# A change to a kernel

A Trainium2 kernel in raw Bass. Each change is traced through the code before it is run; then its result is given, and at the end why.

## The inputs

From the reference program:

~~~python
D_MODEL = 1024
BATCH = 1
SEQ = 512
DEPTH = 1
DEC_BATCH = 8
DEC_SEQ = 8
PAST_LEN = 4096
PAGE_SIZE = 128
N_META = 16
EPS = 1e-6
GLA_HEADS = 4
GLA_DK = 64
GLA_DV = 128
GLA_KW = GLA_HEADS * GLA_DK
GLA_VW = GLA_HEADS * GLA_DV
GLA_RANK = 16
GLA_TAU = 16.0
GLA_CHUNK = 16
SSD_HEADS = 8
SSD_HEADDIM = 64
SSD_INNER = SSD_HEADS * SSD_HEADDIM
SSD_GROUPS = 2
SSD_REP = SSD_HEADS // SSD_GROUPS
SSD_DSTATE = 128
SSD_CONV = 4
SSD_CHUNK = 64
CONV_DIM = SSD_INNER + 2 * SSD_GROUPS * SSD_DSTATE
MIX_WIDTH = GLA_VW + SSD_INNER
PEER_HEADS = 8
PEER_NKEYS = 128
PEER_EXPERTS = PEER_NKEYS * PEER_NKEYS
PEER_QDIM = 128
PEER_TOPK = 16
PEER_BLOCK = 256
IN_SPLITS = (GLA_KW, GLA_KW, GLA_VW, GLA_VW, GLA_RANK, SSD_INNER, CONV_DIM, SSD_HEADS)
IN_WIDTH = GLA_KW + GLA_KW + GLA_VW + GLA_VW + GLA_RANK + SSD_INNER + CONV_DIM + SSD_HEADS
kernel_name = 'hymba_gla_ssd_peer_decoder_step'
~~~

The reference program's inputs, by name, type and shape:

~~~text
x_prompt: float32 [1, 512, 1024]
x_sample: float32 [8, 8, 1024]
state_gla: float32 [1, 8, 4, 64, 128]
state_ssm: float32 [1, 8, 8, 64, 128]
state_conv: float32 [1, 8, 3, 1024]
meta_tokens: float32 [16, 1024]
norm1_w: float32 [1, 1024]
w_in: float32 [1, 1024, 3096]
w_gk2: float32 [1, 16, 256]
b_gk2: float32 [1, 256]
gla_norm_w: float32 [1, 128]
conv_w: float32 [1, 4, 1024]
conv_b: float32 [1, 1024]
dt_bias: float32 [1, 8]
a_log: float32 [1, 8]
d_skip: float32 [1, 8]
ssd_norm_w: float32 [1, 512]
w_out: float32 [1, 1024, 1024]
norm2_w: float32 [1, 1024]
peer_wq: float32 [1, 1024, 1024]
peer_k1: float32 [1, 128, 64]
peer_k2: float32 [1, 128, 64]
peer_u: float32 [1, 16384, 1024]
peer_v: float32 [1, 16384, 1024]
final_norm_w: float32 [1024]
~~~

## The kernel

This version passes the check below. Parts that the changes do not touch are left out, as marked.

~~~python
from contextlib import ExitStack
import numpy as np
import concourse.bass as bass
from concourse import mybir
F32 = mybir.dt.float32
F32R = mybir.dt.float32r
BF16 = mybir.dt.bfloat16
U32 = mybir.dt.uint32
ALU = mybir.AluOpType
ACT = mybir.ActivationFunctionType
AX = mybir.AxisListType
P = 128
D = 1024
KT = D // P
META, SEQ = 16, 512
NPROMPT = META + SEQ
NSEQ, SLEN = 8, 8
T = NPROMPT + NSEQ * SLEN
HALF = T // 2
TILES = 5
EPS = 1e-6
GH, DK, DV = 4, 64, 128
NP = GH // 2
RANK = 16
DT_ROW = 32
C = 16
SH, HD, DS, SG = 8, 64, 128, 2
CONV, CONVD = 4, 1024
CT = CONVD // P
PH, NK, QD, TOPK = 8, 128, 128, 16
# ... lines 31 to 34 left out
TP = T - META
PHALF = TP // 2
TBK = P
TA = TP - TBK
TS = TA // P * P
TO = TA - TS
TB = 16
NBLK = TO // TB
GATE_QUAD = 20
# ... lines 44 to 46 left out
NE = NK
FIRST_QUADS, ROUTE_QUADS = 2, 4
NROW = 8
# ... lines 50 to 54 left out
def rows(i):
    return P if i < TILES - 1 else T - P * (TILES - 1)
def cols(i):
    return slice(P * i, P * i + rows(i))
def peer_rows(i):
    return TBK if i == TILES - 1 else min(P, TA - P * i)
def peer_cols(i):
    a = TA if i == TILES - 1 else P * i
    return slice(a, a + peer_rows(i))
def route_quad(i):
    return 0 if i == 0 else FIRST_QUADS + ROUTE_QUADS * (i - 1)
def u_slot(n):
# ... lines 67 to 75 stand in the diff
        out[name] = (at, at + n)
        at += n
    return out, at
CONST_AT, CONST_N = offsets(CONST_PARTS)
# ... lines 80 to 82 left out
def constants():
    r = np.arange(P)
    seg_b = np.where(r < META, 0, 1 + (r - META) // SLEN)
    chunk_a = r // C
# ... lines 87 to 93 stand in the diff
        "col_a": chunk_a[:, None] == np.arange(P // C)[None, :],
# ... lines 95 to 100 stand in the diff
def bc(ap, axis, n):
    ap = ap.unsqueeze(axis)
    shape = list(ap.shape)
    shape[axis] = n
    return ap.broadcast_to(shape)
def build(nc, d, o):
    base = ExitStack()
    with base:
        def sem(name):
            return base.enter_context(nc.semaphore(name))
        def sb(stack, name, shape, dt=F32):
            return stack.enter_context(nc.sbuf_tensor(name, shape, dt))
        gates_dram = nc.dram_tensor("gates_scratch", (NE, P, TA), F32, kind="Internal").ap()
        hid_dram = nc.dram_tensor("hidden_scratch", (NE, P, TP), F32, kind="Internal").ap()
        h = sb(base, "h", [P, KT, T])
        xc = h
# ... lines 117 to 125 stand in the diff
        gstat = sb(base, "gstat", [P, 2, TILES * GH])
        def cc(name, r=P):
            a, b = CONST_AT[name]
            return cst[0:r, a:b]
# ... lines 130 to 136 stand in the diff
        sg = sb(mix_stack, "sg", [P, 4, T])
        sz = sb(mix_stack, "sz", [P, 4, T])
        row = sb(mix_stack, "row", [1, GH * DK])
        small = sb(mix_stack, "small", [P, KT, DT_ROW + SH])
        wgk = sb(mix_stack, "wgk", [RANK, GH * DK])
        fl = sb(mix_stack, "fl", [DT_ROW + SH, T])
        dt = sb(mix_stack, "dt", [P, 4, TILES * SH])
        dta = sb(mix_stack, "dta", [P, TILES, SH])
        na = sb(mix_stack, "na", [P, SH])
# ... lines 146 to 155 left out
        V = sb(gla, "V", [P, TILES, GH * DV])
# ... lines 157 to 159 left out
        S = sb(gla, "S", [P, 2, NP, DV])
# ... lines 161 to 170 left out
        wv_sb = Ef[:, 0:KT * GH * DV].rearrange("p (k n) -> p k n", k=KT)
# ... lines 172 to 180 left out
        XW = sb(ssd, "XW", [P, 2, SH * HD])
        XWm = sb(ssd, "XWm", [P, 2, SH * HD])
        cum = sb(ssd, "cum", [P, 2, 3, SH])
        H = sb(ssd, "H", [P, 2, SH * HD])
        Hsm = sb(ssd, "Hsm", [P, NSEQ, SH * HD])
# ... lines 186 to 200 left out
        eT = sb(rt, "eT", [P, 3, TO])
# ... lines 202 to 210 left out
        keys = sb(rt2, "keys", [P, NK])
# ... lines 212 to 220 left out
        den = sb(rt2, "den", [P, 2, PH])
# ... lines 222 to 224 left out
        picked = sb(ex, "picked", [P, NROW, D])
# ... lines 226 to 256 stand in the diff
            sem, ["s_zero", "local_done", "s_updated", "inter_done", "o_copied"])
        gsq_ready, gsum_done, gvar_step, g_normed, g_mixed = map(
            sem, ["gsq_ready", "gsum_done", "gvar_step", "g_normed", "g_mixed"])
        x_reloaded, conv_link, conv_done, xc_ready, tr_done, tr_copied = map(
            sem, ["x_reloaded", "conv_link", "conv_done", "xc_ready", "tr_done", "tr_copied"])
        pre_done, ecb_ready, wx_ready, ncum_ready, z_ready, l_exp, m_ready, ct_ready, xw_ready = map(
            sem, ["pre_done", "ecb_ready", "wx_ready", "ncum_ready", "z_ready", "l_exp", "m_ready", "ct_ready", "xw_ready"])
        y_done, y_copied, hloc_done, h_updated, xwm_ready, yz_ready = map(
            sem, ["y_done", "y_copied", "hloc_done", "h_updated", "xwm_ready", "yz_ready"])
        score_done, score_copied, top_sorted, sm_arg, sm_exp, gates_ready = map(
# ... lines 267 to 283 stand in the diff
        def proj_dst_is_dve(n):
# ... lines 285 to 290 left out
        def wait_gates_added(eng):
            for i in range(TS // P):
                eng.wait_ge(gates_added[i], 16 * PH * TOPK)
            eng.wait_ge(gate_stored, 16 * NBLK)
# ... lines 295 to 314 left out
        norm_src = [(h, KT), (mix, 4), (h, KT), (h, KT)]
        norm_base = [0, KT, KT + 4, 2 * KT + 4]
        norm_par = ["norm1", "ssd_w", "norm2", "final"]
# ... lines 318 to 330 stand in the diff
                    sp.wait_ge(proj_done, n - 3)
                sp.dma_start(ring[:, n % 4, :], d["wproj"][n]).then_inc(ring_loaded[n % 4], 16)
            sp.dma_start(hist[:, :, :, :].rearrange("p f b t -> p (f b t)"), d["s_conv"].rearrange("p f b t -> p (f b t)")
                         ).then_inc(hist_loaded, 16)
# ... lines 335 to 353 left out
                load_out(j, 0)
# ... lines 355 to 361 stand in the diff
            for f in range(CT):
# ... lines 363 to 374 left out
            sp.wait_ge(h_updated, TILES + NSEQ)
# ... lines 376 to 382 stand in the diff
                sp.dma_start(ring[:, j, :], d["u"][bass.ds(n, 1), :, :].rearrange("a p n -> p (a n)")
# ... lines 384 to 436 left out
        def _(pe):
            def norm_sum(m, k):
                pe.wait_ge(sq_ready, norm_base[m] + k + 1)
                for y in range(2):
                    mm = pe.matmul(bank[4 + y][:, 0:HALF], ones, sq[:, k % 2, y * HALF:(y + 1) * HALF],
                                   start=(k == 0), stop=(k == norm_src[m][1] - 1))
                mm.then_inc(sq_used, 1)
            def project(n, src, first=0, count=2 * KT, norm=None, at=0, half=HALF):
                if first == 0:
                    pe.wait_ge(ring_loaded[n % 4], 16 * (n // 4 + 1))
                    wait_proj_evacuated(pe, n)
                for m in range(first, first + count):
                    x, k = m // KT, m % KT
                    if norm is not None and x == 0:
                        pe.wait_ge(normed, norm_base[norm] + k + 1)
                    mm = pe.matmul(bank[2 * (n % 2) + x][:, 0:half], ring[:, n % 4, k * P:(k + 1) * P],
# ... lines 453 to 505 stand in the diff
                mm = pe.matmul(out, cc("suf_a" if i < 4 else "suf_b", rows(i))[:, 0:rows(i)], gk[0:rows(i), i, :],
                               start=True, stop=True)
            mm.then_inc(suf_done, 1)
# ... lines 509 to 522 stand in the diff
                    pe.wait_ge(mt_ready, i - 1)
                pe.wait_ge(e_k, u + 1)
                src = E_unit[u % 3][:, 0:rows(i) * C].rearrange("p (t n) -> p t n", t=C)
                for t in range(C):
# ... lines 527 to 529 left out
                    mm = pe.matmul(out, src[:, t, :], cc("head2"), start=True, stop=True)
                mm.then_inc(attn_used, 1)
            project(4, xn)
# ... lines 533 to 539 stand in the diff
                ob = bank[6 + i % 2][:, :].rearrange("p (h t) -> p h t", h=GH)
# ... lines 541 to 547 left out
                for c in range(P // C if i < 4 else SEGS):
# ... lines 549 to 569 left out
                    for p in range(NP):
                        src = Ssm[:, c - 1, p, :] if sample else S[:, n % 2, p, :]
# ... lines 572 to 623 left out
            def to_state(i, c):
# ... lines 625 to 629 left out
                src = XW[0:r, i % 2, :] if i < 4 else XWm[0:r, c % 2, :]
# ... lines 631 to 646 left out
            for i in range(TILES):
# ... lines 648 to 656 left out
                    pe.wait_ge(h_updated, i)
# ... lines 658 to 664 stand in the diff
                    pe.matmul(out, Xd[0:r, i % 2, hh * HD:(hh + 1) * HD], L[0:r, i % 2, hh, 0:r], start=True, stop=(i == 4))
                    if i < 4:
                        mm = pe.matmul(out, H[:, i % 2, hh * HD:(hh + 1) * HD], Ct[:, i % 2, hh, :], start=False, stop=True)
                    else:
                        for c in range(SEGS):
                            a, b = seg_cols(c)
                            src = H[:, i % 2, hh * HD:(hh + 1) * HD] if c == 0 else Hsm[:, c - 1, hh * HD:(hh + 1) * HD]
# ... lines 672 to 714 left out
            def first_scores(hh):
# ... lines 716 to 722 left out
                mm.then_inc(head_scored, 1)
            for n in range(N_FEAT + KT + 1, N_PROJ):
                pe.wait_ge(qlo_ready, n - N_FEAT - KT)
# ... lines 726 to 732 stand in the diff
            first_scores(PH - 1)
            def scores(i):
                if i == 1:
                    pe.wait_ge(head_copied, PH)
# ... lines 737 to 744 left out
            def quad(q, pooled, first=False, gate=None):
                for j in range(4):
# ... lines 747 to 751 left out
                    mm.then_inc(hid_done, 1)
# ... lines 753 to 766 stand in the diff
                    for t in range(4):
                        for z in range(3):
                            mm = pe.matmul(bank[4 + q][:, t * NK:(t + 1) * NK], oneA[:, z, 4 * q + t, :], oneB[:, 4 * q + t, :],
                                           start=(z == 0), stop=(z == 2))
                    mm.then_inc(gate_done, 1)
# ... lines 772 to 781 left out
            for b in range(NBLK):
                quad(GATE_QUAD + 2 * b, False, gate=b)
# ... lines 784 to 820 stand in the diff
# ... lines 821 to 824 left out
            def norm(m, ready):
                src, n = norm_src[m]
                off = 4 if m == 1 else 0
                for k in range(n):
                    ready(k)
                    if k >= 2:
                        act.wait_ge(sq_used, norm_base[m] + k - 1)
                    act.activation(sq[:, k % 2, :], src[:, off + k, :], ACT.Square).then_inc(sq_ready, 1)
# ... lines 833 to 863 stand in the diff
                act.activation(bT[:, p, 512:T], bank[6][:, p * P:p * P + rows(4)], ACT.Copy).then_inc(b_copied, 1)
            act.wait_ge(b_copied, 4)
            act.activation(eb[:, :, :], bT[:, :, :], ACT.Exp).then_inc(eb_ready, 1)
            act.wait_ge(suf_done, 1)
            act.activation(khat[:, 0:2, :], bank[7][:, :].rearrange("p (a b) -> p a b", a=2), ACT.Exp).then_inc(suf_exp, 1)
# ... lines 869 to 1002 left out
            for i in range(TILES):
# ... lines 1004 to 1009 left out
                act.activation(e12[0:r, 2, :, :], e12[0:r, 2, :, :], ACT.Exp).then_inc(sm_exp, 1)
                if i + 1 < TILES:
# ... lines 1012 to 1019 stand in the diff
                quad(GATE_QUAD + 2 * b, gate=b)
                quad(GATE_QUAD + 2 * b + 1)
            with act.Fori(GATE_QUAD + 2 * NBLK, NE // 4 - 1) as q:
                quad(q)
            def split_v(n):
                act.wait_ge(ring_loaded[n % 4], (V_AT + n // 4 + 1) * 16)
                if n >= 4:
                    act.wait_ge(block_done, n - 3)
                act.activation(vsp[:, n % 4, 0, :], ring[:, n % 4, :], ACT.Copy).then_inc(vhi_ready, 1)
            def split_w(n):
                act.wait_ge(gated, n + 1)
# ... lines 1031 to 1036 stand in the diff
                if j == 2:
                    split_w(0)
                    split_w(1)
            split_w(2)
# ... lines 1041 to 1058 stand in the diff
            def link(ins):
# ... lines 1060 to 1109 stand in the diff
            dve.tensor_tensor(dta[:, :, :], dt[:, 0, :].rearrange("p (i h) -> p i h", h=SH), bc(na[:, :], 1, TILES),
                              ALU.mult).then_inc(dt_ready, 1)
# ... lines 1112 to 1143 left out
            dve.wait_ge(suf_done, 1)
# ... lines 1145 to 1147 left out
            dve.wait_ge(eb_ready, 1)
# ... lines 1149 to 1161 stand in the diff
                    mult_k(u + 1)
# ... lines 1163 to 1167 left out
            def conv_step(f, step):
                acc = sq[:, f % 2, :]
                seqs = lambda a: a[:, NPROMPT:T].rearrange("p (b t) -> p b t", b=NSEQ)
                src, acc_s, src_s = h[:, f, :], seqs(acc), seqs(h[:, f, :])
# ... lines 1172 to 1191 left out
            for i in range(TILES):
                for c in range(P // C if i < 4 else SEGS):
# ... lines 1194 to 1205 left out
                    for p in range(NP):
                        src = Ssm[:, c - 1, p, :] if sample else S[:, n % 2, p, :]
# ... lines 1208 to 1336 left out
            for i in range(TILES):
# ... lines 1338 to 1362 left out
                    link(dve.tensor_tensor(pk, bc(rank, 2, TOPK), bc(cc("iota16", r), 1, PH * TOPK), ALU.is_equal))
# ... lines 1364 to 1376 left out
                if i == TILES - 1:
                    dve.tensor_tensor(gate_b[:, :, :], e12[:, 2, :, :], bc(den[:, 1, :], 2, TOPK), ALU.mult)
                    dve.scalar_tensor_tensor(row_index[:, :], e1, float(NK), e2, ALU.mult, ALU.add).then_inc(index_ready, 1)
                    link(dve.scalar_tensor_tensor(w_b[:, :], e2, float(NK), e1, ALU.mult, ALU.add))
                    dve.tensor_scalar(hid_index[:, :], w_b[:, :], float(TP), col, ALU.mult, ALU.add).then_inc(index_ready, 1)
# ... lines 1382 to 1388 stand in the diff
                    link(dve.scalar_tensor_tensor(w_b[0:r, :], e2, float(NK), e1, ALU.mult, ALU.add))
                    dve.tensor_scalar(gate_at[0:r, i, :], w_b[0:r, :], float(TA), col, ALU.mult, ALU.add
# ... lines 1391 to 1397 stand in the diff
                    link(dve.tensor_tensor(eT[:, 2, :], eT[:, 2, :], gparts[:, z, :], ALU.subtract))
            index = bc(cc("iota"), 1, TB)
            for b in range(NBLK):
                own, n = slice(b * TB, (b + 1) * TB), 4 * (GATE_QUAD + 2 * b) - 4
# ... lines 1402 to 1416 left out
                ins.then_inc(one_hot_ready, 1)
                split_u(n + 6)
                split_u(n + 7)
# ... lines 1420 to 1428 stand in the diff
                                  ).then_inc(gated, 1)
# ... lines 1430 to 1454 left out
            for n in range(NE):
# ... lines 1456 to 1459 left out
                while x < NSLOT and x * (NE - SLOT_LAG - 4) <= (n - SLOT_LAG) * NSLOT:
                    add_slot(x)
# ... lines 1462 to 1483 stand in the diff
        def _(pool):
            pool.memset(zero[:, :, :], 0.0).then_inc(zero_ready, 1)
            pool.wait_ge(proj_act, 2)
            for u in range(2 * TILES):
                i, p = u // 2, u % 2
                e = E_unit[u % 3][:, 0:rows(i) * C].rearrange("p (t c s) -> p t c s", t=C, s=C)
# ... lines 1490 to 1496 stand in the diff
                    pool.wait_ge(attn_used, 2 * TILES - 1)
                if i >= 2:
                    pool.wait_ge(local_done, (P // C) * (i - 1))
                pool.tensor_tensor(khm[i % 2][0:r, 0:nch, :], bc(khat[0:r, i, :], 1, nch),
                                   bc(cc("col_a" if i < 4 else "col_b", r), 2, GH * DK), ALU.mult).then_inc(khm_ready, 1)
# ... lines 1502 to 1540 left out
            for i in turns:
                if heads[i] == 0:
# ... lines 1543 to 1551 stand in the diff
                if x >= NROW:
                    pool.wait_ge(slot_added, x - NROW + 1)
                pool.indirect_dma_start(picked[:, x % NROW, :], None, rows_of_v,
# ... lines 1555 to 1565 left out
            for j in range(4):
                pool.wait_ge(hid_stored[j], 16 * (NE // 4))
            for x in range(TOPK):
                pick_hid(x)
            for x in range(NSLOT):
# ... lines 1571 to 1578 stand in the diff
def kernel(x_prompt, x_sample, state_gla, state_ssm, state_conv, meta_tokens, norm1_w, w_in, w_gk2, b_gk2, gla_norm_w,
           conv_w, conv_b, dt_bias, a_log, d_skip, ssd_norm_w, w_out, norm2_w, peer_wq, peer_k1, peer_k2, peer_u, peer_v,
# ... lines 1581 to 1588 left out
    params = {
# ... lines 1590 to 1593 left out
        "a_log": np.tile(np.asarray(a_log), (P, 1)), "dt_bias": np.tile(np.asarray(dt_bias), (P, 1)),
# ... lines 1595 to 1633 left out
~~~

## The check

Each version is built for the chip and then run in the instruction-level simulator with its race detector on. The run must end, and the outputs must be finite and agree with the reference within bounds. A version can fail by a data race, a semaphore race, a deadlock, NaN or inf, wrong values, a read of memory that it has not written, or a refusal by the build. The simulator fills memory that was never written with NaN and refuses most reads of bytes that still belong to an earlier tile. The race detector takes semaphore waits and drains, with what follows from them, as order. Queue order serves between TensorE's matmuls and transposes, except in the row-tile case below; on another engine it does not order a compute instruction's write after an earlier compute instruction's read, whatever the distance. It also counts as data races, when nothing orders them, two engines on one PSUM bank and 32-partition quadrant, reads included; two matmuls from different row tiles of one tiling mode into one bank and quadrant; and two Pool instructions in which different Q7 cores both read or both write the same 16 partitions, the cores being counted from each operand's start partition. A wait on an engine's compute instruction covers its earlier compute instructions. Most reads of SBUF or PSUM bytes last written under another tensor's name are refused, padding included.

## Change 1, to the kernel above

~~~diff
--- before.py
+++ after.py
@@ -67,9 +67,9 @@
     return (n + 2) % NU
 def seg_cols(r):
     return (0, META) if r == 0 else (META + SLEN * (r - 1), META + SLEN * r)
-CONST_PARTS = [("ident", P), ("incl_a", P), ("incl_b", P), ("suf_a", P), ("suf_b", P),
+CONST_PARTS = [("ident", P), ("ones", P), ("incl_a", P), ("incl_b", P), ("suf_a", P), ("suf_b", P),
                ("tincl_a", P), ("tsuf_a", P), ("neg_a", P), ("neg_b", P), ("col_a", P // C), ("col_b", SEGS),
-               ("head2", 2), ("iota", NK), ("iota16", TOPK), ("column", TILES)]
+               ("head2", 2), ("iota", NK), ("iota16", TOPK), ("eps", 1), ("column", TILES)]
 def offsets(parts):
     out, at = {}, 0
     for name, n in parts:
@@ -87,7 +87,7 @@
     le, gt = r[:, None] <= r[None, :], r[:, None] > r[None, :]
     same_a, same_b = chunk_a[:, None] == chunk_a[None, :], seg_b[:, None] == seg_b[None, :]
     parts = {
-        "ident": np.eye(P),
+        "ident": np.eye(P), "ones": np.ones((P, P)),
         "incl_a": le & same_a, "incl_b": le & same_b, "suf_a": gt & same_a, "suf_b": gt & same_b,
         "tincl_a": le, "tsuf_a": gt,
         "neg_a": np.where(le, 0.0, -1e30), "neg_b": np.where(le & same_b, 0.0, -1e30),
@@ -95,6 +95,7 @@
         "col_b": seg_b[:, None] == np.arange(SEGS)[None, :],
         "head2": (r // DK)[:, None] == np.arange(2)[None, :],
         "iota": np.tile(np.arange(NK), (P, 1)), "iota16": np.tile(np.arange(TOPK), (P, 1)),
+        "eps": np.full((P, 1), EPS),
         "column": np.stack([peer_cols(i).start + r for i in range(TILES)], axis=1),
     }
     return np.concatenate([np.asarray(parts[n], np.float32) for n, _ in CONST_PARTS], axis=1)
@@ -117,9 +118,6 @@
         xn = sb(base, "xn", [P, KT, T])
         ring = sb(base, "ring", [P, 4, D])
         cst = sb(base, "cst", [P, CONST_N])
-        ones_sb = sb(base, "ones_sb", [P, P])
-        eps_sb = sb(base, "eps_sb", [P, 1])
-        rtok = sb(base, "rtok", [P, TILES])
         zero = sb(base, "zero", [P, 1, TS // 2])
         prm = sb(base, "prm", [P, PARAM_N])
         sq = sb(base, "sq", [P, 2, T])
@@ -130,7 +128,7 @@
         def pp(name):
             a, b = PARAM_AT[name]
             return prm[:, a:b]
-        ident, ones, eps = cc("ident"), ones_sb[:, :], eps_sb[:, :]
+        ident, ones = cc("ident"), cc("ones")
         bank = [base.enter_context(nc.psum_tensor(f"bank{n}", [P, 512], F32)) for n in range(8)]
         mix_stack = ExitStack()
         mix = sb(mix_stack, "mix", [P, 8, T])
@@ -226,31 +224,28 @@
         acc = sb(ex, "acc", [P, 2, D])
         sb(ex, "u_place", [P, 9472])
         G = sb(ex, "G", [P, 8, TA])
-        squares = picked[:, :, :].rearrange("p a b -> p (a b)")[:, 0:KT * T].rearrange("p (k t) -> p k t", k=KT)
         vsp = sb(ex, "vsp", [P, 4, 2, D], F32R)
         W = sb(ex, "W", [P, 4, 2, TA], F32R)
         ex.close()
         x_loaded = [sem(f"x_loaded{k}") for k in range(KT)]
-        prm_loaded, const_loaded, small_loaded, wv_loaded, sgla_loaded = map(
-            sem, ["prm_loaded", "const_loaded", "small_loaded", "wv_loaded", "sgla_loaded"])
-        ones_ready, raw_ready, rtok_ready = map(sem, ["ones_ready", "raw_ready", "rtok_ready"])
-        hist_loaded, hsm_keys_loaded = map(sem, ["hist_loaded", "hsm_keys_loaded"])
+        const_loaded, small_loaded, wv_loaded, sgla_loaded = map(
+            sem, ["const_loaded", "small_loaded", "wv_loaded", "sgla_loaded"])
+        hist_loaded, hsm_loaded, keys_loaded = map(sem, ["hist_loaded", "hsm_loaded", "keys_loaded"])
         ring_loaded = [sem(f"ring_loaded{s}") for s in range(4)]
         U_AT, V_AT = N_PROJ // 4, N_PROJ // 4 + NE // 4
         hid_loaded = [sem(f"hid_loaded{s}") for s in range(8)]
         hid_stored = [sem(f"hid_stored{s}") for s in range(4)]
-        g_first = sem("g_first")
         stored = sem("stored")
         MIXERS_STORED = 16 * (2 + 1 + CT + 2)
         proj_done, proj_act, proj_dve = map(sem, ["proj_done", "proj_act", "proj_dve"])
         half_done, half_copied, x_added = map(sem, ["half_done", "half_copied", "x_added"])
         sq_ready, sq_used, root_ready, normed = map(sem, ["sq_ready", "sq_used", "root_ready", "normed"])
-        fl_step, dt_step, dt_ready = map(
-            sem, ["fl_step", "dt_step", "dt_ready"])
+        fl_done, fl_copied, dtl_done, dtl_copied, dt_step, dt_ready, a_exp = map(
+            sem, ["fl_done", "fl_copied", "dtl_done", "dtl_copied", "dt_step", "dt_ready", "a_exp"])
         gk_done, gk_copied, gk_step, gk_ready, v_done, v_copied = map(
             sem, ["gk_done", "gk_copied", "gk_step", "gk_ready", "v_done", "v_copied"])
-        b_done, b_copied, eb_ready, suf_done, suf_exp, khat_step, qb_ready = map(
-            sem, ["b_done", "b_copied", "eb_ready", "suf_done", "suf_exp", "khat_step", "qb_ready"])
+        b_done, b_copied, eb_ready, suf_done, suf_exp, ktok_done, khat_ready, qb_ready = map(
+            sem, ["b_done", "b_copied", "eb_ready", "suf_done", "suf_exp", "ktok_done", "khat_ready", "qb_ready"])
         e_arg, e_exp, e_q, e_k, attn_used, mt_ready, khm_ready = map(
             sem, ["e_arg", "e_exp", "e_q", "e_k", "attn_used", "mt_ready", "khm_ready"])
         s_zero, local_done, s_updated, inter_done, o_copied = map(
@@ -267,17 +262,16 @@
             sem, ["score_done", "score_copied", "top_sorted", "sm_arg", "sm_exp", "gates_ready"])
         zero_ready, zeroed = sem("zero_ready"), sem("zeroed")
         gates_added = [sem(f"gates_added{i}") for i in range(TS // P)]
-        head_scored, head_copied, e_step, one_hot_step, one_hot_ready, gate_done, gate_copied, gate_stored = map(
-            sem, ["head_scored", "head_copied", "e_step", "one_hot_step", "one_hot_ready", "gate_done",
+        head_scored, head_copied, e_ready, e_turned, e_copied, one_hot_step, one_hot_ready, gate_done, gate_copied, gate_stored = map(
+            sem, ["head_scored", "head_copied", "e_ready", "e_turned", "e_copied", "one_hot_step", "one_hot_ready", "gate_done",
                   "gate_copied", "gate_stored"])
         qhi_ready, qlo_ready = sem("qhi_ready"), sem("qlo_ready")
         xh_ready, xl_ready, uhi_ready, ulo_first, ulo_ready, hid_done, gelu_ready = map(
             sem, ["xh_ready", "xl_ready", "uhi_ready", "ulo_first", "ulo_ready", "hid_done", "gelu_ready"])
         vhi_ready, vlo_ready, gated, whi_ready, wlo_ready, block_done = map(
             sem, ["vhi_ready", "vlo_ready", "gated", "whi_ready", "wlo_ready", "block_done"])
-        index_ready, w_ready, slot_added, acc_ready, dense_added, turned_b, peer_added, pool_paired, dve_paired = map(
-            sem, ["index_ready", "w_ready", "slot_added", "acc_ready", "dense_added", "turned_b", "peer_added",
-                  "pool_paired", "dve_paired"])
+        index_ready, w_ready, slot_added, acc_ready, dense_added, turned_b, peer_added = map(
+            sem, ["index_ready", "w_ready", "slot_added", "acc_ready", "dense_added", "turned_b", "peer_added"])
         row_loaded = [sem(f"row_loaded{x}") for x in range(NROW)]
         picked_hid = [sem(f"picked_hid{x}") for x in range(2)]
         chain, achain = sem("chain"), sem("achain")
@@ -318,13 +312,13 @@
         block = base.enter_context(nc.Block())
         @block.sync
         def _(sp):
-            sp.dma_start(prm[:, :], d["param"]).then_inc(prm_loaded, 16)
             for k in range(KT):
                 sp.dma_start(h[:, k, :], d["xT"][:, k, :]).then_inc(x_loaded[k], 16)
+            sp.dma_start(cst[:, :], d["const"]).then_inc(const_loaded, 16)
+            sp.dma_start(prm[:, :], d["param"]).then_inc(const_loaded, 16)
+            sp.dma_start(row[:, :], d["rows"]).then_inc(small_loaded, 16)
             sp.dma_start(small[:, :, :], d["wsmall"]).then_inc(small_loaded, 16)
-            sp.dma_start(row[:, :], d["rows"]).then_inc(small_loaded, 16)
             sp.dma_start(wgk[:, :], d["w_gk2"]).then_inc(small_loaded, 16)
-            sp.dma_start(cst[:, :], d["const"]).then_inc(const_loaded, 16)
             sp.dma_start(wv_sb, d["wv"]).then_inc(wv_loaded, 16)
             def load_w(n):
                 if n >= 4:
@@ -355,7 +349,7 @@
             sp.wait_ge(s_updated, PROMPT_CHUNKS)
             sp.dma_start(o["gla_p"], S[:, PROMPT_CHUNKS % 2, :, :]).then_inc(stored, 16)
             sp.wait_ge(s_updated, CHUNKS)
-            sp.dma_start(Hsm[:, :, :], d["s_ssm"]).then_inc(hsm_keys_loaded, 16)
+            sp.dma_start(Hsm[:, :, :], d["s_ssm"]).then_inc(hsm_loaded, 16)
             sp.dma_start(o["gla_s"], Ssm[:, :, :, :]).then_inc(stored, 16)
             sp.wait_ge(xc_ready, CT)
             sp.dma_start(o["conv_p"], tails[:, :, 0, :]).then_inc(stored, 16)
@@ -376,7 +370,7 @@
             sp.dma_start(o["ssm_s"], Hsm[:, :, :]).then_inc(stored, 16)
             sp.wait_ge(stored, MIXERS_STORED)
             sp.wait_ge(proj_done, N_FEAT + KT)
-            sp.dma_start(keys[:, :], d["keys"]).then_inc(hsm_keys_loaded, 16)
+            sp.dma_start(keys[:, :], d["keys"]).then_inc(keys_loaded, 16)
             for n in range(N_FEAT + KT + 4, N_PROJ):
                 load_w(n)
             def load_u(n, j):
@@ -453,53 +447,44 @@
                                    src[:, k, at + x * half:at + (x + 1) * half], start=(k == 0), stop=(k == KT - 1))
                 if first + count == 2 * KT:
                     mm.then_inc(proj_done, 1)
-            pe.wait_ge(ones_ready, 1)
+            pe.wait_ge(const_loaded, 32)
             for k in range(KT):
                 norm_sum(0, k)
             pe.wait_ge(small_loaded, 48)
             for x in range(2):
                 for k in range(KT):
                     if x == 0:
-                        pe.wait_ge(raw_ready, k + 1)
-                    mm = pe.matmul(bank[x][0:DT_ROW + SH, 0:HALF], small[:, k, :], mix[:, k, x * HALF:(x + 1) * HALF],
+                        pe.wait_ge(normed, norm_base[0] + k + 1)
+                    mm = pe.matmul(bank[x][0:DT_ROW + SH, 0:HALF], small[:, k, :], xn[:, k, x * HALF:(x + 1) * HALF],
                                    start=(k == 0), stop=(k == KT - 1))
-            mm.then_inc(fl_step, 1)
-            def values(i, b):
-                for k in range(KT):
-                    mm = pe.matmul(bank[b][0:rows(i), :], mix[:, k, cols(i)], wv_sb[:, k, :], start=(k == 0), stop=(k == KT - 1))
-                mm.then_inc(v_done, 1)
-            pe.wait_ge(wv_loaded, 16)
-            values(0, 2)
-            pe.wait_ge(fl_step, 3)
-            for i in range(TILES):
-                mm = pe.matmul(bank[4][0:rows(i), i:i + 1], sq[0:1, 0, cols(i)], ones[0:1, 0:1], start=True, stop=True)
-            mm.then_inc(rtok_ready, 1)
-            pe.wait_ge(const_loaded, 16)
+            mm.then_inc(fl_done, 1)
+            pe.wait_ge(fl_copied, 2)
             for i in range(TILES):
                 mm = pe.matmul(bank[5][0:rows(i), SH * i:SH * i + SH], fl[DT_ROW:DT_ROW + SH, cols(i)],
                                ident[DT_ROW:DT_ROW + SH, DT_ROW:DT_ROW + SH], start=True, stop=True)
-            mm.then_inc(fl_step, 1)
+            mm.then_inc(dtl_done, 1)
             for i in range(TILES):
                 out = bank[6 + i % 2][0:rows(i), 0:GH * DK]
                 if i >= 2:
                     pe.wait_ge(gk_copied, i - 1)
                 pe.matmul(out, fl[0:RANK, cols(i)], wgk[:, :], start=True, stop=False)
                 pe.matmul(out, ones[0:1, 0:rows(i)], row[0:1, :], start=False, stop=True).then_inc(gk_done, 1)
-            values(1, 3)
-            values(2, 0)
-            values(3, 1)
-            pe.wait_ge(v_copied, 1)
-            values(4, 2)
+            pe.wait_ge(wv_loaded, 16)
+            for i in range(TILES):
+                if i >= 2:
+                    pe.wait_ge(v_copied, i - 1)
+                for k in range(KT):
+                    mm = pe.matmul(bank[2 + i % 2][0:rows(i), :], xn[:, k, cols(i)], wv_sb[:, k, :],
+                                   start=(k == 0), stop=(k == KT - 1))
+                mm.then_inc(v_done, 1)
             pe.wait_ge(gk_ready, 1)
-            pe.wait_ge(fl_step, 5)
-            pe.wait_ge(rtok_ready, 2)
+            pe.wait_ge(dtl_copied, 1)
             for p in range(NP):
                 for i in range(TILES):
                     out = bank[4 + p][:, cols(i)] if i < 4 else bank[6][:, p * P:p * P + rows(i)]
                     mm = pe.matmul(out, gk[0:rows(i), i, p * P:(p + 1) * P],
                                    cc("incl_a" if i < 4 else "incl_b", rows(i))[:, 0:rows(i)], start=True, stop=True)
             mm.then_inc(b_done, 1)
-            pe.wait_ge(v_copied, 4)
             for i in range(TILES):
                 out = [bank[7][:, 0:256], bank[7][:, 256:512], bank[0][:, 0:256], bank[0][:, 256:512],
                        bank[1][0:rows(4), 0:256]][i]
@@ -509,14 +494,14 @@
             pe.wait_ge(v_copied, TILES)
             pe.wait_ge(suf_exp, 3)
             for n in range(4):
-                project(n, xn, norm=0)
+                project(n, xn)
             pe.wait_ge(b_copied, 4)
             pe.wait_ge(proj_act, 4)
             for i in range(TILES):
                 for p in range(NP):
                     mm = pe.transpose(bank[4 + i // 2][0:rows(i), (i % 2) * 256 + p * P:(i % 2) * 256 + (p + 1) * P],
                                       kT[:, p, cols(i)], ident)
-            mm.then_inc(khat_step, 1)
+            mm.then_inc(ktok_done, 1)
             def attn(u, n=None):
                 i, p = u // 2, u % 2
                 if p == 0 and i >= 2:
@@ -533,7 +518,7 @@
             project(5, xn)
             for u in range(2 * TILES):
                 attn(u, 6 + u if u < 9 else None)
-            pe.wait_ge(khat_step, 2)
+            pe.wait_ge(khat_ready, 1)
             n = 0
             for i in range(TILES):
                 r = rows(i)
@@ -658,7 +643,7 @@
                 else:
                     pe.wait_ge(s_zero, 2)
                 if i == 4:
-                    pe.wait_ge(hsm_keys_loaded, 16)
+                    pe.wait_ge(hsm_loaded, 16)
                 for hh in range(SH):
                     q = (hh % 2) * HD
                     out = bank[4][q:q + HD, (hh // 2) * P:(hh // 2) * P + r]
@@ -726,7 +711,7 @@
                 wait_proj_evacuated(pe, n)
                 split_product(2 * (n % 2), n % 2).then_inc(proj_done, 1)
                 if n == N_FEAT + KT + 1:
-                    pe.wait_ge(hsm_keys_loaded, 32)
+                    pe.wait_ge(keys_loaded, 16)
                 if n >= N_FEAT + KT + 2:
                     first_scores(n - N_FEAT - KT - 2)
             first_scores(PH - 2)
@@ -753,14 +738,14 @@
                     if gate is not None and j == 2:
                         gate_block(gate)
             def turn_picks():
-                pe.wait_ge(e_step, 1)
+                pe.wait_ge(e_ready, 1)
                 pe.wait_ge(score_copied, 4 * (TILES - 1))
                 for x in range(3):
                     mm = pe.transpose(bank[4][:, x * TO:(x + 1) * TO], e_o[0:TO, x, :], ident[0:TO, 0:TO])
-                mm.then_inc(e_step, 1)
+                mm.then_inc(e_turned, 1)
             def gate_block(b):
                 pe.wait_ge(one_hot_ready, b + 1)
-                pe.wait_ge(e_step, 3)
+                pe.wait_ge(e_copied, 1)
                 for q in range(TB // 4):
                     if b >= 1:
                         pe.wait_ge(gate_copied, (b - 1) * (TB // 4) + q + 1)
@@ -784,37 +769,27 @@
                 quad(GATE_QUAD + 2 * b + 1, False)
             with pe.Fori(GATE_QUAD + 2 * NBLK, NE // 4) as q:
                 quad(q, False)
-            def turn_gathered():
-                pe.wait_ge(acc_ready, 1)
-                pe.wait_ge(dense_added, 4)
-                for k in range(KT):
-                    mm = pe.transpose(bank[6 + k // 4][:, k % 4 * P:(k % 4 + 1) * P], acc[:, 0, k * P:(k + 1) * P], ident)
-                    if k % 4 == 3:
-                        mm.then_inc(turned_b, 1)
             def second(n):
                 pe.wait_ge(vlo_ready, n + 1)
                 pe.wait_ge(wlo_ready, n + 1)
                 for k in range(KT):
                     if n == 0 and k == 4:
                         pe.wait_ge(gelu_ready, NE)
-                    if n == NE - 1 and k == 5:
-                        turn_gathered()
                     hi, lo = (vsp[:, n % 4, z, k * P:(k + 1) * P] for z in range(2))
                     for w, z in ((hi, 0), (hi, 1), (lo, 0)):
                         mm = pe.matmul(bank[(k + 4) % 8][:, 0:TA], w, W[:, n % 4, z, :],
                                        start=(n == 0 and w is hi and z == 0), stop=(n == NE - 1 and w is lo))
-                    if n == NE - 1 or k == KT - 1:
-                        mm.then_inc(block_done, 1)
+                mm.then_inc(block_done, 1)
             for n in range(NE):
                 second(n)
-            for k, (ready, count) in {0: (sq_ready, norm_base[3] + 6), 1: (sq_ready, norm_base[3] + 6), 2: (pool_paired, 1),
-                                      4: (dve_paired, 1), 6: (dve_paired, 2)}.items():
-                pe.wait_ge(ready, count)
-                for y in range(2):
-                    mm = pe.matmul(bank[4 + y][:, 0:HALF], ones, squares[:, k, y * HALF:(y + 1) * HALF],
-                                   start=(k == 0), stop=(k == 6))
-                    if k == 6:
-                        mm.then_inc(sq_used, 1)
+            pe.wait_ge(acc_ready, 1)
+            pe.wait_ge(dense_added, 4)
+            for k in range(KT):
+                mm = pe.transpose(bank[6 + k // 4][:, k % 4 * P:(k % 4 + 1) * P], acc[:, 0, k * P:(k + 1) * P], ident)
+                if k % 4 == 3:
+                    mm.then_inc(turned_b, 1)
+            for k in range(KT):
+                norm_sum(3, k)
         @block.scalar
         def _(act):
             linked = [0]
@@ -833,31 +808,31 @@
                 act.wait_ge(sq_used, norm_base[m] + n)
                 for y in range(2):
                     act.activation(sq[:, 0, y * HALF:(y + 1) * HALF], bank[4 + y][:, 0:HALF], ACT.Sqrt,
-                                   scale=1.0 / (n * P), bias=eps).then_inc(root_ready, 1)
+                                   scale=1.0 / (n * P), bias=cc("eps")).then_inc(root_ready, 1)
             def from_pair(n, dst, func=ACT.Copy, scale=1.0, half=HALF):
                 act.wait_ge(proj_done, n + 1)
                 for x in range(2):
                     ins = act.activation(dst[:, x * half:(x + 1) * half], bank[2 * (n % 2) + x][:, 0:half], func, scale=scale)
                 ins.then_inc(proj_act, 1)
-            act.wait_ge(ones_ready, 1)
+            act.wait_ge(const_loaded, 32)
             norm(0, lambda k: act.wait_ge(x_loaded[k], 16))
-            act.wait_ge(prm_loaded, 16)
-            act.activation(na[:, :], pp("a_log"), ACT.Exp).then_inc(dt_step, 1)
-            act.wait_ge(fl_step, 5)
+            act.activation(na[:, :], pp("a_log"), ACT.Exp).then_inc(a_exp, 1)
+            act.wait_ge(fl_done, 1)
+            for x in range(2):
+                act.activation(fl[:, x * HALF:(x + 1) * HALF], bank[x][0:DT_ROW + SH, 0:HALF], ACT.Copy).then_inc(fl_copied, 1)
+            act.wait_ge(dtl_copied, 1)
             link(act.activation(dt[:, 1, :], dt[:, 0, :], ACT.Abs))
             act.activation(dt[:, 1, :], dt[:, 1, :], ACT.Exp, scale=-1.0).then_inc(dt_step, 1)
-            act.wait_ge(dt_step, 3)
+            act.wait_ge(dt_step, 2)
             act.activation(dt[:, 3, :], dt[:, 2, :], ACT.Ln).then_inc(dt_step, 1)
             act.wait_ge(gk_copied, TILES)
             link(act.activation(tmp[:, 0, :, :], gk[:, :, :], ACT.Abs))
             act.activation(tmp[:, 0, :, :], tmp[:, 0, :, :], ACT.Exp, scale=-1.0).then_inc(gk_step, 1)
             act.wait_ge(gk_step, 3)
             act.activation(tmp[:, 1, :, :], tmp[:, 1, :, :], ACT.Ln).then_inc(gk_step, 1)
-            act.wait_ge(rtok_ready, 2)
             for i in range(TILES):
                 act.wait_ge(v_done, i + 1)
-                act.activation(V[0:rows(i), i, :], bank[[2, 3, 0, 1, 2][i]][0:rows(i), :], ACT.Copy,
-                               scale=rtok[0:rows(i), i:i + 1]).then_inc(v_copied, 1)
+                act.activation(V[0:rows(i), i, :], bank[2 + i % 2][0:rows(i), :], ACT.Copy).then_inc(v_copied, 1)
             act.wait_ge(b_done, 1)
             for p in range(NP):
                 act.activation(bT[:, p, 0:512], bank[4 + p][:, :], ACT.Copy).then_inc(b_copied, 1)
@@ -1012,8 +987,8 @@
                     copy_scores(i + 1)
                 with act.Fori(at, route_quad(i + 1)) as q:
                     quad(q)
-            act.wait_ge(e_step, 2)
-            act.activation(eT[:, :, :], bank[4][:, 0:3 * TO].rearrange("p (x t) -> p x t", x=3), ACT.Copy).then_inc(e_step, 1)
+            act.wait_ge(e_turned, 1)
+            act.activation(eT[:, :, :], bank[4][:, 0:3 * TO].rearrange("p (x t) -> p x t", x=3), ACT.Copy).then_inc(e_copied, 1)
             with act.Fori(route_quad(TILES), GATE_QUAD) as q:
                 quad(q)
             for b in range(NBLK):
@@ -1031,6 +1006,10 @@
                 act.activation(W[:, n % 4, 0, :], sq[:, n % 2, 0:TA], ACT.Copy).then_inc(whi_ready, 1)
             for j in range(4):
                 n = NE - 4 + j
+                if j == 3:
+                    wait_gates_added(act)
+                    for m in range(8):
+                        act.dma_start(G[:, m, :], gates_dram[m, :, :]).then_inc(hid_loaded[m], 16)
                 gelu(n, j, NE // 4 - 1)
                 if j < 3:
                     split_v(j)
@@ -1041,18 +1020,7 @@
             for n in range(3, NE):
                 split_v(n)
                 split_w(n)
-            dense, own = slice(0, META + TA), slice(META + TA, T)
-            act.activation(gstat[:, 0, 0:1], gstat[:, 1, 0:1], ACT.Sqrt)
-            for k in range(KT):
-                if k == 5:
-                    act.wait_ge(peer_added, 2)
-                    act.activation(squares[:, :, own], h[:, :, own], ACT.Square).then_inc(sq_ready, 1)
-                act.wait_ge(dense_added, k + 1)
-                act.activation(squares[:, k, dense], h[:, k, dense], ACT.Square).then_inc(sq_ready, 1)
-            for y in range(2):
-                act.wait_ge(sq_used, norm_base[3] + y + 1)
-                act.activation(sq[:, 0, y * HALF:(y + 1) * HALF], bank[4 + y][:, 0:HALF], ACT.Sqrt,
-                               scale=1.0 / D, bias=eps).then_inc(root_ready, 1)
+            norm(3, lambda k: act.wait_ge(peer_added, k // 4 + 1))
         @block.vector
         def _(dve):
             linked = [0]
@@ -1060,50 +1028,33 @@
                 linked[0] += 1
                 ins.then_inc(chain, 1)
                 dve.wait_ge(chain, linked[0])
-            def root(m):
+            def norm(m):
+                src, n = norm_src[m]
+                off = 4 if m == 1 else 0
+                dst = mix if m == 1 else xn
                 for y in range(2):
                     dve.wait_ge(root_ready, 2 * m + y + 1)
                     rstd = sq[:, 0, y * HALF:(y + 1) * HALF]
                     link(dve.reciprocal(rstd, rstd))
-            def norm(m):
-                src, n = norm_src[m]
-                off = 4 if m == 1 else 0
-                dst = mix if m == 1 else xn
-                if m > 0:
-                    root(m)
                 w = pp(norm_par[m])
                 for k in range(n):
                     dve.scalar_tensor_tensor(dst[:, off + k, :], src[:, off + k, :], w[:, k:k + 1], sq[:, 0, :],
                                              ALU.mult, ALU.mult).then_inc(normed, 1)
-            dve.memset(eps, EPS)
-            dve.memset(ones, 1.0).then_inc(ones_ready, 1)
+            dve.wait_ge(const_loaded, 32)
             dve.memset(S[:, 0, :, :], 0.0).then_inc(s_zero, 1)
             dve.memset(gk[:, TILES - 1, :], 0.0)
             link(dve.memset(dt[:, 0, :], 0.0))
-            dve.wait_ge(prm_loaded, 16)
-            for k in range(KT):
-                dve.wait_ge(x_loaded[k], 16)
-                dve.tensor_scalar(mix[:, k, :], h[:, k, :], pp("norm1")[:, k:k + 1], None, ALU.mult).then_inc(raw_ready, 1)
-            root(0)
-            dve.wait_ge(fl_step, 1)
-            for x in range(2):
-                half = slice(x * HALF, (x + 1) * HALF)
-                dve.tensor_tensor(fl[:, half], bank[x][0:DT_ROW + SH, 0:HALF], sq[0:DT_ROW + SH, 0, half], ALU.mult).then_inc(fl_step, 1)
             norm(0)
-            dve.wait_ge(rtok_ready, 1)
-            dve.tensor_copy(rtok[:, 0:TILES - 1], bank[4][:, 0:TILES - 1])
-            dve.tensor_copy(rtok[0:rows(TILES - 1), TILES - 1:TILES], bank[4][0:rows(TILES - 1), TILES - 1:TILES]).then_inc(rtok_ready, 1)
-            dve.wait_ge(const_loaded, 16)
-            dve.wait_ge(dt_step, 1)
+            dve.wait_ge(a_exp, 1)
             link(dve.tensor_scalar(na[:, :], na[:, :], -1.0, None, ALU.mult))
-            dve.wait_ge(fl_step, 4)
+            dve.wait_ge(dtl_done, 1)
             dve.tensor_tensor(dt[:, 0, 0:4 * SH].rearrange("p (i h) -> p i h", h=SH),
                               bank[5][:, 0:4 * SH].rearrange("p (i h) -> p i h", h=SH), bc(pp("dt_bias"), 1, 4), ALU.add)
             dve.tensor_tensor(dt[0:rows(4), 0, 4 * SH:5 * SH], bank[5][0:rows(4), 4 * SH:5 * SH], pp("dt_bias")[0:rows(4), :],
-                              ALU.add).then_inc(fl_step, 1)
-            dve.wait_ge(dt_step, 2)
+                              ALU.add).then_inc(dtl_copied, 1)
+            dve.wait_ge(dt_step, 1)
             dve.tensor_scalar(dt[:, 2, :], dt[:, 1, :], 1.0, None, ALU.add).then_inc(dt_step, 1)
-            dve.wait_ge(dt_step, 4)
+            dve.wait_ge(dt_step, 3)
             link(dve.scalar_tensor_tensor(dt[:, 1, :], dt[:, 2, :], -1.0, dt[:, 1, :], ALU.add, ALU.subtract))
             link(dve.tensor_tensor(dt[:, 3, :], dt[:, 3, :], dt[:, 1, :], ALU.subtract))
             link(dve.scalar_tensor_tensor(dt[:, 0, :], dt[:, 0, :], 0.0, dt[:, 3, :], ALU.max, ALU.add))
@@ -1149,13 +1100,13 @@
             dve.tensor_tensor(qz[0:DK, :, 0, :], qT[0:DK, :, :], eb[0:DK, :, :], ALU.mult)
             dve.tensor_tensor(qz[DK:P, :, 1, :], qT[DK:P, :, :], eb[DK:P, :, :], ALU.mult).then_inc(qb_ready, 1)
             dve.wait_ge(proj_act, 4)
-            dve.wait_ge(khat_step, 1)
+            dve.wait_ge(ktok_done, 1)
             dve.wait_ge(suf_exp, 3)
             for q in range(2):
                 dve.tensor_tensor(khat[:, 2 * q:2 * q + 2, :], khat[:, 2 * q:2 * q + 2, :],
                                   bank[4 + q][:, :].rearrange("p (a b) -> p a b", a=2), ALU.mult)
             dve.tensor_tensor(khat[0:rows(4), 4, :], khat[0:rows(4), 4, :], bank[6][0:rows(4), 0:256], ALU.mult
-                              ).then_inc(khat_step, 1)
+                              ).then_inc(khat_ready, 1)
             mult_k(0)
             for u in range(2 * TILES):
                 if u + 1 < 2 * TILES:
@@ -1382,7 +1333,7 @@
                 elif i == TILES - 2:
                     dve.tensor_copy(e_o[0:r, 0:2, :], e12[0:r, 0:2, :, :].rearrange("p x h k -> p x (h k)"))
                     dve.tensor_tensor(e_o[0:r, 2, :].rearrange("p (h k) -> p h k", h=PH), e12[0:r, 2, :, :],
-                                      bc(den[0:r, 1, :], 2, TOPK), ALU.mult).then_inc(e_step, 1)
+                                      bc(den[0:r, 1, :], 2, TOPK), ALU.mult).then_inc(e_ready, 1)
                 else:
                     dve.tensor_tensor(gate_val[0:r, i, :, :], e12[0:r, 2, :, :], bc(den[0:r, 1, :], 2, TOPK), ALU.mult
                                       ).then_inc(gates_ready, 1)
@@ -1391,7 +1342,7 @@
                                       ).then_inc(gates_ready, 1)
             for n in range(next_split[0], 4 * GATE_QUAD - 4):
                 split_u(n)
-            dve.wait_ge(e_step, 3)
+            dve.wait_ge(e_copied, 1)
             for z in range(3):
                 link(dve.tensor_copy(gparts[:, z, :], eT[:, 2, :]))
                 if z < 2:
@@ -1420,9 +1371,7 @@
             for n in range(4 * (GATE_QUAD + 2 * NBLK) - 4, NE):
                 split_u(n)
             def gate(n):
-                if n == 0:
-                    dve.wait_ge(g_first, 8 * 16)
-                dve.wait_ge(hid_loaded[n % 8], 16 + n // 8 * 32)
+                dve.wait_ge(hid_loaded[n % 8], 32 + n // 8 * 32)
                 if n >= 2:
                     dve.wait_ge(wlo_ready, n - 1)
                 dve.tensor_tensor(sq[:, n % 2, 0:TA], xn[:, n % 8, 0:TA], G[:, n % 8, :], ALU.mult
@@ -1462,22 +1411,14 @@
                     x += 1
             dve.wait_ge(slot_added, NSLOT)
             dve.tensor_tensor(acc[:, 0, :], acc[:, 0, :], acc[:, 1, :], ALU.add).then_inc(acc_ready, 1)
-            def add_dense(k):
-                dve.wait_ge(block_done, NE + k)
+            dve.wait_ge(block_done, NE)
+            for k in range(KT):
                 dve.tensor_tensor(h[:, k, META:META + TA], h[:, k, META:META + TA], bank[(k + 4) % 8][:, 0:TA], ALU.add
                                   ).then_inc(dense_added, 1)
-            for k in range(5):
-                add_dense(k)
             for y in range(2):
                 dve.wait_ge(turned_b, y + 1)
                 dve.tensor_tensor(h[:, 4 * y:4 * y + 4, META + TA:T], h[:, 4 * y:4 * y + 4, META + TA:T],
                                   bank[6 + y][:, :].rearrange("p (k t) -> p k t", k=4), ALU.add).then_inc(peer_added, 1)
-            for k in range(5, KT):
-                add_dense(k)
-            for k in (4, 6):
-                dve.wait_ge(sq_ready, norm_base[3] + k + 3)
-                dve.tensor_tensor(squares[:, k, :], squares[:, k, :], squares[:, k + 1, :], ALU.add).then_inc(dve_paired, 1)
-            dve.wait_ge(dense_added, KT)
             dve.wait_ge(peer_added, 2)
             norm(3)
         @block.gpsimd
@@ -1490,7 +1431,7 @@
                 pool.wait_ge(e_exp, u + 1)
                 pool.tensor_tensor(e, e, bc(qT[:, p, cols(i)].rearrange("p (c t) -> p t c", t=C), 3, C), ALU.mult
                                    ).then_inc(e_q, 1)
-            pool.wait_ge(khat_step, 2)
+            pool.wait_ge(khat_ready, 1)
             def chunk_rows(i):
                 r, nch = rows(i), (P // C if i < 4 else SEGS)
                 if i == 0:
@@ -1543,9 +1484,6 @@
                     pool.wait_ge(gates_ready, 2 * (i + 1))
                 add_gates(i, heads[i])
                 heads[i] += 1
-            wait_gates_added(pool)
-            for n in range(8):
-                pool.dma_start(G[:, n, :], gates_dram[n, :, :]).then_inc(g_first, 16)
             rows_of_v = d["v"].rearrange("a g r n -> (a g r) n")
             hid_flat = hid_dram.rearrange("n p t -> (n p t)").unsqueeze(1)
             def pick_row(x):
@@ -1571,8 +1509,6 @@
                 pick_row(x)
                 if x + TOPK < NSLOT:
                     pick_hid(x + TOPK)
-            pool.wait_ge(sq_ready, norm_base[3] + 6)
-            pool.tensor_tensor(squares[:, 2, :], squares[:, 2, :], squares[:, 3, :], ALU.add).then_inc(pool_paired, 1)
 def feature_tiles(w):
     n = w.shape[1] // P
     return w.reshape(KT, P, n, P).transpose(2, 1, 0, 3).reshape(n, P, D)
~~~

### Trace

1. Hunks in order.
 - CONST_PARTS and constants: "ones" and "eps" become columns of `cst`. `ones_sb`, `eps_sb` and `rtok` go.
 - ex stack: the `squares` view of `picked` goes.
 - Semaphores: `prm_loaded` folds into `const_loaded`; `hsm_keys_loaded`, `fl_step`, `khat_step` and `e_step` split into single-purpose names; `g_first`, `pool_paired` and `dve_paired` go.
 - SP: load order, plus hsm/keys names.
 - PE: `small` and V matmuls read `xn`; V uses banks 2 and 3 only; the tail gets plain transposes and `norm_sum(3, k)`; `block_done` rises once per n.
 - ACT: `fl` copies, no V scale, eight G loads at `j == 3`, `norm(3, ...)`.
 - DVE: no raw path; `gate` waits `32 + n // 8 * 32`; the dense adds run together.
 - Pool: the first eight G loads and the pairing add go.

2. Do the merged load counts add up? `cst` and `prm` each add 16 to `const_loaded`, and PE, ACT and DVE wait for 32, which is the sum. `small_loaded` takes three loads and PE waits 48. `cst` grows by 129 columns while 129 + 5 leave, so space shrinks. `cc("eps")` is a [P,1] fp32 bias in SBUF, which is legal, and ACT has waited for 32 before its first Sqrt. These counts hold.

3. Head of the kernel. ACT squares `h`, PE sums into banks 4 and 5, ACT takes roots (`root_ready` 1 and 2), and DVE inverts them and writes `xn` with `normed` 1..8. PE waits `normed` 1..8 in the x == 0 trips, then writes banks 0 and 1, `fl_done` = 1. ACT copies, `fl_copied` = 2, and PE continues to bank 5. Could bank 5 still be read by ACT's Sqrt? `normed` follows both roots, so no. DVE's read of bank 5 ends with `dtl_copied`, which PE awaits before the b matmuls write it.

4. `dt_step`: ACT Exp makes 1, DVE waits 1 and makes 2, ACT waits 2 and Ln makes 3, DVE waits 3. The separate `a_exp` carries `na`. The renumbering is consistent.

5. V: tile 2 returns to bank 2 after `v_copied` 1, tile 3 to bank 3 after 2, tile 4 to bank 2 after 3. The removed `v_copied, 4` wait guarded banks 0 and 1, which V no longer uses; those hold only `fl` sums, copied before `fl_copied` 2. The first `project` waits `v_copied` TILES and `suf_exp` 3. Its dropped `norm=0` is covered by the `normed` 8 that PE already met. ACT reaches the V copies after `gk_step` 3, which needs DVE and the gk matmuls, all issued before V on PE. No cycle here.

6. Renamed chains. `ktok_done` 1 leads to DVE, then `khat_ready` 1 to PE and Pool. `e_ready` 1 leads to PE, `e_turned` 1 to ACT, `e_copied` 1 to PE and DVE. `hsm_loaded` 16 and `keys_loaded` 16 have one printed load each. All single producers.

7. First G loads. Before, Pool ran `wait_gates_added(pool)` and loaded G for n = 0..7 on `g_first`; `gate(0)` waited 128 there and 16 on `hid_loaded[0]`. So SP supplies 16 per slot in the first round, the `xn` load, and 32 per slot in later rounds. Now ACT adds the missing 16 by `act.dma_start(G[:, m, :], ...).then_inc(hid_loaded[m], 16)`, and `gate(0)` waits 32. The sums agree: n = 0 needs 32, n = 8 needs 64.

8. Where in ACT's stream do those loads stand? They sit in `if j == 3:`, ahead of `gelu(NE - 1, 3, ...)`. Run the loop.
 - j = 0: gelu(124), split_v(0).
 - j = 1: gelu(125), split_v(1).
 - j = 2: gelu(126), split_v(2), then `if j == 2:` with `split_w(0)` and `split_w(1)`.
 - j = 3: the eight loads, gelu(127).
 `split_w(0)` begins with `act.wait_ge(gated, n + 1)`, that is `gated` >= 1, and it comes before j = 3.

9. Who can raise `gated` to 1? Its only printed increment is in DVE's `gate(n)`, and `gate(0)` first meets `dve.wait_ge(hid_loaded[0], 32)`. SP's first-round load gives 16. The other 16 comes from ACT's load of G slot 0, which ACT issues only after passing `gated` >= 1.

10. Could SP's second-round loads fill the count instead? SP's load code is left out. Those loads overwrite `xn[:, 0, :]` and `G[:, 0, :]`, which `gate(0)` reads, so they must follow `gated` 1 for the earlier version to be free of races, and that is the value being waited for. In the earlier version, `gate(8)` waited 48, so 16 was the whole first-round supply. No other printed instruction increments `hid_loaded`.

11. The cycle is closed: ACT at `split_w(0)` waits for DVE's `gate(0)`, and DVE waits for a DMA that ACT has yet to issue. The Trainium skill's architecture page says that each engine has its own instruction stream and program counter and synchronizes through semaphores; ACT's wait therefore holds its later DMA issue. In the earlier code Pool issued the loads, so no such edge existed. PE stalls too: `second(0)` needs `vlo_ready` 1 and `wlo_ready` 1, and neither comes.

12. Remaining places. In the tail, `block_done` reaches NE = 128 after the last n. DVE adds all eight banks, PE turns into banks 6 and 7 after `dense_added` 4 (banks 4..7 read), and norm_sum(3) writes banks 4 and 5, both already read. `norm_base[3]` = 20 equals the earlier `sq_used` total of 8 + 4 + 8. ACT's `peer_added, k // 4 + 1` covers the h tiles it squares. The tail looks sound but is not reached.

13. Weighing: the early rewrites close, with matching counts. The moved G loads make ACT wait on work that depends on its own later instruction, on every schedule. No earlier race or unwritten read was found in the printed lines. The run is expected to stop with ACT at `gated` >= 1 and DVE at `hid_loaded[0]` >= 32.

Verdict before the run: it deadlocks (chance of passing: 4 in 100).

### Result

The version deadlocked.

~~~text
DeadlockException: Deadlock detected!
simulate(): machine quiescent with 13 timeline(s) still parked — deadlock:
  Core 0: SP waits for ACT, ACT waits for DVE, DVE waits for SP.
  The program has branches, so an instruction said to be still to come may never run.
  Core 0: SP is stuck at I-462 (DMACopy, kernel.py:415): gelu_ready (Sem230) is 127 and must be >= 128. ACT I-12258 (Activation, kernel.py:950) would add 1, but comes 14 instructions after I-12240, where ACT is stuck.
  Core 0: ACT is stuck at I-12240 (Activation, kernel.py:1006): gated (Sem233) is 0 and must be >= 1. DVE I-15167 (TensorTensor, kernel.py:1377) would add 1, but DVE is stuck at it; 127 more instructions would add to it.
  Core
~~~

## Trying a fix

Steps 8 to 11 found it: ACT I-12240 is `split_w(0)` at `gated` 0; DVE's stuck TensorTensor is `gate(0)`'s multiply. SP's `gelu_ready` 127 of 128 follows, since gelu(127) stands behind ACT's wait. The message is cut after "Core".

~~~diff
--- before.py
+++ after.py
@@ -1007,12 +1007,11 @@
             for j in range(4):
                 n = NE - 4 + j
-                if j == 3:
-                    wait_gates_added(act)
-                    for m in range(8):
-                        act.dma_start(G[:, m, :], gates_dram[m, :, :]).then_inc(hid_loaded[m], 16)
                 gelu(n, j, NE // 4 - 1)
                 if j < 3:
                     split_v(j)
                 if j == 2:
+                    wait_gates_added(act)
+                    for m in range(8):
+                        act.dma_start(G[:, m, :], gates_dram[m, :, :]).then_inc(hid_loaded[m], 16)
                     split_w(0)
                     split_w(1)
~~~

ACT now issues all eight G loads before it waits for `gated`, so `hid_loaded[0]` can reach 32. The passing kernel also needed the added gates and SP's 16 before ACT could leave `split_w(0)`, so the earlier wait should close no new cycle. Counts and space are unchanged. The risk is a fault in the rewritten tail, which the failing run never reached; the printed waits there look sufficient. Chance of passing: 86 in 100.

The patched version passed the check.

The pass confirms the placement: the loads follow `wait_gates_added(act)` and precede the first `gated` wait. It was not run on a chip. The patch cures the cycle and gives up nothing of the change, since the loads stay on ACT. SP's load lines are left out; that SP supplies the other 16 is inferred from the wait for 16 in the version before the change. The report's summary has DVE waiting for SP, and the message is cut before any line on DVE's own wait. That ACT's load was the missing one is therefore read from the printed waits and increments, and the patch, which moves only that block, bears it out. The rewritten head and tail passed only together with the rest, so no hunk is proven alone.

## Why change 1 failed

A DMA that an engine issues stands behind every earlier wait in that engine's stream, so none of those waits may depend on its completion. By the Trainium skill's architecture page each engine runs its own instruction stream and synchronizes through semaphores; a chip would hang too (not run). Before the change Pool issued these loads on `g_first`, and ACT's wait for `gated` did not hold them.

The trace in hindsight. The trace's verdict was right. Steps 8, 9 and 11 decided it. Step 9's "SP's first-round load gives 16" rests on left-out lines, though the wait for 16 in the version before the change bears out the count. The trace did not foresee SP's own stop, which follows from the last gelu standing behind ACT's wait.

The passing run of the patched version bears out what steps 3 to 6 and 12 expect of the early chains and the tail.

To carry over. When a DMA issue moves to another engine's queue, list the waits ahead of it on that queue and check that none depends, directly or through other engines, on that DMA's own completion.
